# A change to a kernel

A Trainium2 kernel in raw Bass. Each change is traced through the code before it is run; then its result is given, and at the end why.

## The inputs

From the reference program:

~~~python
D_MODEL = 1024
BATCH = 1
SEQ = 512
DEPTH = 1
N_META = 16
ATT_HEADS = 4
ATT_HEAD_DIM = 64
ATT_V_DIM = 2 * ATT_HEAD_DIM
REC_HEADS = 4
REC_DK = 128
REC_DV = 128
ATT_WIDTH = ATT_HEADS * ATT_V_DIM
REC_WIDTH = REC_HEADS * REC_DV
MIX_WIDTH = ATT_WIDTH + REC_WIDTH
COL_SIZES = (
    ATT_HEADS * 2 * ATT_HEAD_DIM,
    ATT_HEADS * 2 * ATT_HEAD_DIM,
    ATT_WIDTH,
    REC_HEADS * REC_DK,
    REC_HEADS * REC_DK,
    REC_WIDTH,
    REC_WIDTH,
)
IN_COLS = sum(COL_SIZES)
SPLIT_POINTS = tuple(int(v) for v in np.cumsum(COL_SIZES)[:-1])
Q_BLOCK = 128
REC_CHUNK = 64
ROPE_THETA = 10000.0
PEER_HEADS = 8
PEER_QUERY_DIM = 256
N_KEYS = 128
N_EXPERTS = N_KEYS * N_KEYS
PEER_TOPK = 16
PEER_BLOCK = 128
EPS = 1e-6
CHUNK = 64
N_HEADS_SB = 8
HEAD_DIM_SB = 64
D_SB = N_HEADS_SB * HEAD_DIM_SB
N_GROUPS_SGU = 8
GROUP_DIM_SGU = 64
D_SGU = N_GROUPS_SGU * GROUP_DIM_SGU
SGU_CHUNK = 128
IN_WIDTHS = (D_SB, D_SB, D_SB, D_SB, D_SGU, D_SGU, D_SGU, D_MODEL, D_MODEL)
def setup_inputs(seed=0):
    out = dict(first_inputs(seed))
    for name, value in second_inputs(seed + 1).items():
        if name != "x":
            out[name + "_2"] = value
    return out
def setup_inputs(seed=0):
    import zlib
    import numpy as np
    out = dict(_drawn_inputs(seed))
    spreads = {}
    factors = {'rec_norm_w': 9.238,
     'diff_lambda_k2': 5.903,
     'diff_subln_w': 2.716,
     'sgu_ln_g_2': 3.324,
     'sgu_ln_b_2': 3.339,
     'b_spatial_2': 2.982,
     'diff_lambda_q1': 2.971,
     'ffn_norm_w': 3.597}
    for name, (base, spread) in spreads.items():
        noise = np.random.default_rng([zlib.crc32(name.encode()), seed]).standard_normal(out[name].shape)
        drawn = base * np.exp(spread * noise) if base else spread * noise
        out[name] = __import__('jax').numpy.asarray(drawn.astype(out[name].dtype))
    for name, factor in factors.items():
        out[name] = (out[name] * factor).astype(out[name].dtype)
    return out
~~~

## The kernel

This version passes the check below. Parts that the changes do not touch are left out, as marked.

~~~python
import math
from contextlib import ExitStack
import numpy as np
import concourse.bass as bass
from concourse import mybir
ALU = mybir.AluOpType
ACT = mybir.ActivationFunctionType
AXX = mybir.AxisListType.X
F32 = mybir.dt.float32
U32 = mybir.dt.uint32
I32 = mybir.dt.int32
P = 128
D = 1024
KT = D // P
SEQ = 512
NB = SEQ // P
NM = 16
T = NM + SEQ
W = 512
HA, DH = 4, 64
HR = 4
LEVELS = 7
HP = 8
NK = 128
TOP = 16
# ... lines 26 to 28 left out
BATCH = 2
PER_HEAD = TOP // BATCH
PER_BLOCK = HP * PER_HEAD
RING = 8
LEAD = 2
HEADS = NB * HP
# ... lines 35 to 41 left out
AREA = 16896
RA = RB = 3
NW = 4
TILE = KT * P
PRE = [(0,), (1,), (2, 3)]
# ... lines 47 to 52 stand in the diff
ROWS_2 = {"v2": 2, "za": 3, "ub": 4, "vb": 5, "zb": 6}
def heads_per_unit(b):
    return max(1, 4 // (b + 1)) if b != 2 else 1
def unit_heads(b, u):
# ... lines 57 to 62 left out
def pairs_of(steps, n=2):
    return [steps[i:i + n] for i in range(0, len(steps), n)]
def weave(chain, fill):
    rows, used = [], 0
    for r, row in enumerate(chain):
# ... lines 68 to 76 left out
    rows = [[] for _ in range(n)]
# ... lines 78 to 87 left out
def mixing_rows(g):
    n = 2 // len(g)
    rows = [[("n0", g[0])], [("norm1", g[0])] + [("n0", b) for b in g[1:]]] + [[("norm1", b)] for b in g[1:]]
    rows += pairs_of(tiles("rf", g), n)
    second = pairs_of(tiles("rq", g), n)
    second[0] = second[0] + [("lam",)] * (g == (0,)) + [("fs", g)]
# ... lines 94 to 110 left out
        last, every = 2 * (HA * (k + 1) - 1) + 3, 1 if b == g[-1] else 2
# ... lines 112 to 117 left out
def opening_rows():
# ... lines 119 to 122 left out
    rows = [[("n0", b)], [("norm1", b)], rf, [("fs", g)], rq[0:2], [("lam",)], rq[2:4], [("f", b)], [("fq", g)]]
# ... lines 124 to 128 left out
    rows += [[("r2", b), ("uw", b, 3), ("r3", b)], [("uv", b, 2), ("ut", b, 3)], [("uv", b, 3)], [("a1", b), ("a2", b), ("a3", b)]]
    return rows + [tiles("out", g, 0) + tiles("out", g, 1)]
def opening_keys():
# ... lines 132 to 143 stand in the diff
    return [("wq", b, i, t) for t in range(4)] + [("sc", b, i)]
def normal_rows2(b):
    return [[(name, b)] for name in ("n1", "m1", "n2", "n3")]
def second_rows(g):
    n = 2 // len(g)
    rows = shared(tiles("q2", g) + tiles("k2", g), 7 // n)
    for name in ("v2", "vb", "ub", "zb"):
# ... lines 151 to 154 left out
    gate = pairs_of(tiles("za", g), n)
# ... lines 156 to 160 left out
    for r, row in enumerate(att):
# ... lines 162 to 184 left out
def last_rows(b):
    g = (b,)
    rows = [[("n1", b), ("m1", b), ("n2", b), ("n3", b)], tiles("q2", g) + tiles("k2", g)]
    fill = [tiles(name, g) for name in ("v2", "vb", "ub", "zb", "za")]
# ... lines 189 to 192 left out
    for n in range(len(units) + 3):
        row = {4: [("fin", b - 1)], 5: [("fd", b - 1), ("store", b - 1)]}.get(n, [])
# ... lines 195 to 205 left out
def use(s):
# ... lines 207 to 209 left out
    nb = len(g) if isinstance(g, tuple) else 1
    meta = 1 if (g == 0 or g == (0,)) else 0
    if name in COLS_IN or name in COLS_2 or name == "wq":
        return 1, 0, 1
    if name in ROWS_IN or name in ROWS_2 or name in ("ga", "gb"):
# ... lines 215 to 227 stand in the diff
def tensor_work(s):
    if len(s) == 1:
        return 0
    name, g = s[0], s[1]
    nb = len(g) if isinstance(g, tuple) else 1
# ... lines 233 to 239 stand in the diff
    return {"norm1": 2, "n3": 2, "xt": 2, "rotk": nb, "rotq": nb, "lm": 2, "kdt": 1, "st": 3, "r3": 1, "a3": 1, "us": nk,
            "ut": nk / 4, "uv": nk / 4, "zs": nk / 2, "zt": 1, "zv": 1, "sg": 2, "yt": 2, "mt": 2}.get(name, 0)
LEAST = 3
TABLES = {ACT.Exp: "natural_log_exp_and_others", ACT.Ln: "natural_log_exp_and_others", ACT.Gelu: "gelu_and_others",
          ACT.Gelu_apprx_tanh: "gelu_apprx_tanh_and_others", ACT.Silu: "silu_and_others", ACT.Sigmoid: "sigmoid_and_others"}
def spread(rows, lo, hi, ticks):
    assert len(rows) <= hi - lo, (len(rows), lo, hi)
    work = [max(LEAST, sum(map(tensor_work, row))) for row in rows]
    done, at = 0, lo - 1
    for i, (row, w) in enumerate(zip(rows, work)):
# ... lines 250 to 252 left out
class Open:
    def __init__(self):
        self.chunk = self.scores = self.rows = False
    def now(self):
        return self.chunk or self.scores
    def add(self, s):
        if s[0] in ROWS_IN or s[0] in ROWS_2 or s[0] in ("ga", "gb"):
            self.chunk = s[-1] != 3
        elif s[0] in ("us", "ue"):
            self.scores = s[0] == "us"
        elif s[0] in ("zs", "zd"):
            self.rows = s[0] == "zs"
# ... lines 265 to 297 stand in the diff
            ticks[k][gaps[k][0]:gaps[k][0]] = steps
def make_plan():
    first = [("consts",)] + flat(opening_rows()) + opening_keys()
    n = NB * PER_BLOCK
    ticks = [[] for _ in range(n)]
    q3 = PER_BLOCK * 41 // 64
    spread(mixing_rows((1,)) + input_rows(1), 0, q3, ticks)
    spread(mixing_rows((2, 3)) + input_rows(2), q3, PER_BLOCK + q3 + 3, ticks)
    spread([[("ldpost",)], [], *normal_rows2(0)], PER_BLOCK + q3 + 5, 2 * PER_BLOCK, ticks)
    at = 2 * PER_BLOCK
    rows = input_rows(3) + [[], []]
    for i, row in enumerate(normal_rows2(1)):
# ... lines 310 to 328 left out
def ends():
    a, b, w, a_at, b_at, freed, loads = 0, 0, 0, {}, {}, [], []
    for s in PLAN:
# ... lines 332 to 335 left out
        if ut:
            loads.append(s)
            if ua:
                freed.append(("a", a))
            elif ub:
                freed.append(("b", b))
            else:
                w += 1
                freed.append(("w", w))
    return a_at, b_at, loads, freed
A_AT, B_AT, LOADS, FREED = ends()
# ... lines 347 to 355 stand in the diff
def last_tile(name, g, *more):
    return (name, g, *more, 3)
class Arena:
    def __init__(self, tensor, at, end):
        self.tensor, self.at, self.end = tensor, at, end
    def take(self, n):
        ap = self.tensor[:, self.at:self.at + n]
        self.at += n
        assert self.at <= self.end, (self.at, self.end)
        return ap
def cut(ap, *dims):
    names = "abcd"[:len(dims)]
    return ap.rearrange(f"p ({' '.join(names)}) -> p {' '.join(names)}", **dict(zip(names, dims)))
def build(nc, t, out):
    ctx = ExitStack()
    with ctx:
        def sb(name, words, dt=F32):
            return ctx.enter_context(nc.sbuf_tensor(name, [P, words], dt))
        def sem(name):
            return ctx.enter_context(nc.semaphore(name))
# ... lines 376 to 381 left out
        h1 = cut(sb("h1", NB * D)[:, :], NB, D)
        an = sb("an", D)[:, :]
# ... lines 384 to 387 left out
        sc = cut(sb("sc", 2 * W)[:, :], 2, W)
        xnT = cut(sb("xnT", KT * P)[:, :], KT, P)
        qp = cut(sb("qp", 4 * P)[:, :], 4, P)
# ... lines 391 to 396 left out
        ffnwT = small.take(KT)
# ... lines 398 to 409 left out
        rs = small.take(21)
# ... lines 411 to 448 left out
        S = p1.take(W)
# ... lines 450 to 485 left out
        p3 = Arena(area, 0, AREA)
        GM2 = max(len(g) for g in POST)
        k2T = cut(p3.take(4 * SEQ), 4, SEQ)
        v2 = cut(p3.take(NB * W), NB, W)
        lng = p3.take(W)
        lnb = p3.take(W)
# ... lines 492 to 500 stand in the diff
        soft = zone2[:, 4 * W:5 * W]
        rcs = zone2[:, 5 * W:6 * W]
        seg2 = zone2[:, 6 * W:7 * W]
        w2T = cut(zone2[:, 7 * W:9 * W], 2, W)
        ub = cut(zone2[:, 0:W * GM2], GM2, W)
        zb = cut(zone2[:, 2 * W:2 * W + W * GM2], GM2, W)
        yT_words = zone2[:, 0:KT * P * GM2]
# ... lines 508 to 513 stand in the diff
        ub_last, zb_last, vc_last, vq_last, up_last = (p4.take(W) for _ in range(5))
        ga_last, gb_last = cut(p4.take(2 * W), 2, W), cut(p4.take(2 * W), 2, W)
        yT_last, merged_last = p4.take(KT * P), p4.take(D)
        consts = sem("consts")
        meta_sums, meta_roots, meta_rows = sem("meta_sums"), sem("meta_roots"), sem("meta_rows")
        ld_x, ld_m, ld_c, ld_h = [sem("ld_x0"), sem("ld_x1")], sem("ld_m"), sem("ld_c"), sem("ld_h")
        ld_i, ld_k, ld_w = sem("ld_i"), sem("ld_k"), sem("ld_w")
        ld_f, ld_n, ld_p, ld_a, ld_l = sem("ld_f"), sem("ld_n"), sem("ld_p"), sem("ld_a"), sem("ld_l")
        w_full = [sem(f"w_full{i}") for i in range(NW)]
        w_done = sem("w_done")
        a_full, a_free = sem("a_full"), sem("a_free")
        b_full, b_free = sem("b_full"), sem("b_free")
        act_s, dve_s = sem("act_s"), sem("dve_s")
        rows_done = sem("rows_done")
        lam_sums, lam_exps = sem("lam_sums"), sem("lam_exps")
        f_sig, f_raw, g_done = sem("f_sig"), sem("f_raw"), sem("g_done")
        d_done, ex_done, x_ready = sem("d_done"), sem("ex_done"), sem("x_ready")
# ... lines 531 to 537 stand in the diff
        dots_ready, hid_ready, mix_ready = sem("dots_ready"), sem("hid_ready"), sem("mix_ready")
        y_free = sem("y_free")
        r1_done, h1_done = sem("r1_done"), sem("h1_done")
        l_ready, w_ready = sem("l_ready"), sem("w_ready")
        ln_r, ln_rt, ln_v = sem("ln_r"), sem("ln_rt"), sem("ln_v")
        y_ready = sem("y_ready")
        rf_done, fin_ready, stored = sem("rf_done"), sem("fin_ready"), sem("stored")
        block = ctx.enter_context(nc.Block())
        FIRST = (("ident", ident), ("normw", normw))
        CONSTS = (("lblog", lblog), ("lam_in", lam_in), ("recw", recw),
                  ("rotm", rotm), ("tri", tri),
                  ("sublnw", sublnw), ("iota", iota), ("token_mask", token_mask), ("stri", stri),
# ... lines 550 to 555 stand in the diff
            n = P * len(g) + (NM if g == (0,) else 0)
            return cut(aT_words[:, 0:KT * n], KT, n)
        def index2(b):
            return b - POST_OF[b][0]
        def attention_buffers(b):
            return (es, wts, wT, o_att[:, index(b), :]) if b else (es0, wts0, wT0, o_att0)
        def gate_of(b):
            return rec_gate[:, index(b), :] if b else gate0
        def normal(b):
            return an_next if index(b) else an
        def angles_from(g):
            return NM + P * g[0] if before(g) else 0
        def before(g):
            n = PRE.index(g)
# ... lines 570 to 575 stand in the diff
            if last:
                return fw, ld_f, 16
            if b == NB - 1:
                return uv_rows[:, (GATHERS - RING) % RING, 0:D], ld_l, 16
            return (norm_w, ld_n, 16) if b == NB - 2 else (norm_w, ld_p, 16 * POST_CONSTS)
        @block.sync
        def _(sp):
            n = 0
            def load_tile():
                nonlocal n
                if n >= NW:
                    kind, count = FREED[n - NW]
                    sp.wait_ge({"a": a_full, "b": b_full, "w": w_done}[kind], count)
                s = LOADS[n]
                if s[0] == "sc":
                    src, slot = t["skT"][s[2]], wbuf[:, n % NW, 0:W]
                elif s[0] == "s1":
                    src, slot = t["skT"][s[2]][:, 2 * P * s[3]:2 * P * (s[3] + 1)], wbuf[:, n % NW, 0:2 * P]
                else:
                    src, slot = t["wt"][tile_index(s)], wbuf[:, n % NW, :]
                sp.dma_start(slot, src).then_inc(w_full[n % NW], 16)
                n += 1
            def load_x(b):
                if b:
                    free = 0 if index(b) else ROW_BUFFER_FREE[("n0", b)]
                    sp.wait_ge(b_full, max(B_AT[("a3", before(GROUP_OF[b])[-1])], free))
                sp.dma_start(normal(b), t["x"][P * b:P * (b + 1), :]).then_inc(ld_x[index(b)], 16)
            def load_angles(g):
                at, end = angles_from(g), NM + P * (g[-1] + 1)
                if before(g):
                    sp.wait_ge(b_free, B_AT[("rotq", before(g))])
                for name, dst in (("cosT", cosT), ("sinT", sinT)):
                    sp.dma_start(dst[:, 0:end - at], t[name][:, at:end]).then_inc(ld_a, 16)
            def load_final_norm():
                sp.wait_ge(xn_done, NB)
                sp.dma_start(fw, t["finw"].broadcast_to([P, D])).then_inc(ld_f, 16)
            def load_block_norm():
                sp.wait_ge(b_full, B_AT[("ud", POST[0], 1, 1)])
                sp.dma_start(norm_w, t["finw1"].broadcast_to([P, D])).then_inc(ld_n, 16)
            def load_last_norm():
                sp.wait_ge(uv_free, GATHERS - RING + BATCH)
                sp.dma_start(uv_rows[:, (GATHERS - RING) % RING, 0:D], t["finw1"].broadcast_to([P, D])).then_inc(ld_l, 16)
            def load_residual(b):
                sp.dma_start(h1[:, b, :], t["x"][P * b:P * (b + 1), :]).then_inc(ld_h, 16)
            for s in PLAN:
                if s[0] == "n0":
                    load_x(s[1])
                    if s[1] == 0:
                        sp.dma_start(uv_rows[0:NM, RING - 1, 0:D], t["meta"]).then_inc(ld_m, 16)
                        for name, dst in FIRST:
                            sp.dma_start(dst, t[name]).then_inc(ld_i, 16)
# ... lines 627 to 631 left out
                elif s[0] == "ldpost":
                    sp.wait_ge(b_free, B_AT[("out", PRE[-1], 1, 3)])
                    sp.dma_start(lng, t["lng"].broadcast_to([P, W])).then_inc(ld_p, 16)
                    sp.dma_start(lnb, t["lnb"].broadcast_to([P, W])).then_inc(ld_p, 16)
                    sp.dma_start(wsT, t["wsT"]).then_inc(ld_p, 16)
                    sp.dma_start(norm_w, t["finw1"].broadcast_to([P, D])).then_inc(ld_p, 16)
# ... lines 638 to 643 left out
                elif s[0] == "store":
                    b = s[1]
                    sp.wait_ge(fin_ready, b + 1)
                    sp.dma_start(out[P * b:P * (b + 1), :], h1[:, b, :]).then_inc(stored, 16)
# ... lines 648 to 659 left out
        def _(pe):
            na, nb, nw, rows = [0], [0], [0], [0]
            open_banks = []
            def a_bank():
                n = na[0]
                if n >= RA:
                    pe.wait_ge(a_free, n - RA + 1)
                na[0] += 1
                return psum_a[n % RA]
            def b_bank():
# ... lines 670 to 679 left out
            def mm(o, l, r, start, stop):
                return nc.tensor.matmul(o, l, r, start=start, stop=stop, skip_group_check=True)
            def cols_tile(src, n):
                w = cut(tile(), KT, P)
                ps = a_bank()
                for k in range(KT):
                    last = mm(ps[:, 0:n], w[:, k, :], src[:, k, 0:n], k == 0, k == KT - 1)
                last.then_inc(a_full, 1)
# ... lines 688 to 705 left out
            def transposes(src, bank, full):
                for h in range(2):
                    ps = bank()
                    for k in range(4):
                        last = nc.tensor.transpose(ps[:, P * k:P * (k + 1)], src[:, P * (4 * h + k):P * (4 * h + k + 1)], ident)
                    last.then_inc(full, 1)
# ... lines 712 to 770 left out
            def mixed_rows(n, src):
# ... lines 772 to 775 left out
                last.then_inc(b_full, 1)
            def rotate(src, width):
                per = W // width
                for i in range(0, HA, per):
                    mm(b_bank()[:, :], rotm, src[:, i:i + per, :], True, True).then_inc(b_full, 1)
            def scores(b, hh):
                j = index(b)
                q = cut(qT_words[:, 0:HA * P * len(GROUP_OF[b])], HA, P * len(GROUP_OF[b]))
                pe.wait_ge(b_free, B_AT[("rotq", GROUP_OF[b])])
                end = NM + P * (b + 1)
                lo = NM if b == NB - 1 else 0
                for part in range(2):
# ... lines 788 to 790 left out
                    mm(ps[:, end - lo - P:end - lo], ident, tri, False, True).then_inc(a_full, 1)
                if lo:
                    mm(a_bank()[:, 0:2 * NM], q[:, hh, P * j:P * (j + 1)], k_meta[:, hh, :, :], True, True).then_inc(a_full, 1)
            def turned_weights(b, hh):
# ... lines 795 to 799 left out
                for i in range(b + 1):
                    if i == 3:
                        last.then_inc(a_full, 1)
# ... lines 803 to 805 left out
                last.then_inc(a_full, 1)
            def weighted_values(b, hh):
                pe.wait_ge(a_free, A_AT[("ut", b, hh)])
                ps = a_bank()
                c = slice(P * hh, P * (hh + 1))
                turned = attention_buffers(b)[2]
                mm(ps[:, 0:P], turned[0:NM, 0:P], v[0:NM, 4, c], True, False)
# ... lines 813 to 825 stand in the diff
                ps = a_bank()
                for k in range(2):
                    last = mm(ps[:, P * k:P * (k + 1)], qp[:, 2 * h + k, :], sk[:, k, :], True, True)
                last.then_inc(a_full, 1)
            def weighted_rows(k):
                b = k // PER_BLOCK
                first, final = k % PER_BLOCK == 0, (k + 1) % PER_BLOCK == 0
                if first:
                    if b:
                        pe.wait_ge(y_free, b)
                    pe.wait_ge(b_free, B_AT[("out", GROUP_OF[b], 1, 3)])
# ... lines 837 to 847 left out
            def stick_scores(b, u):
# ... lines 849 to 851 left out
                if u == 0 and b == g[0]:
                    pe.wait_ge(a_free, A_AT[("k2", g, 3)])
# ... lines 854 to 859 left out
                last.then_inc(b_full, 1)
            def turned_sticks(b, u, n):
# ... lines 862 to 865 left out
                last.then_inc(a_full, 1)
# ... lines 867 to 895 left out
            for s in PLAN:
# ... lines 897 to 904 left out
                elif name in COLS_IN:
                    g, i = s[1:]
                    if name == "rf" and i == 0:
                        pe.wait_ge(b_free, B_AT[("norm1", g[-1])])
# ... lines 909 to 920 left out
                elif name == "rotk":
                    g = s[1]
                    pe.wait_ge(a_free, A_AT[("ak", g, 3)])
                    pe.wait_ge(ld_c, LOADED_C)
                    rotate(kT[:, :, NM + P * g[0]:NM + P * (g[-1] + 1)], P * len(g))
                    if g[0] == 0:
                        mm(b_bank()[:, 0:HA * NM], rotm, kT[:, :, 0:NM], True, True).then_inc(b_full, 1)
                elif name == "rotq":
                    g = s[1]
                    pe.wait_ge(a_free, A_AT[("aq", g, 3)])
# ... lines 931 to 937 left out
                elif name == "out":
                    g, c, i = s[1:]
                    if c == 0 and i == 0:
# ... lines 941 to 952 stand in the diff
                    head_scores(*s[1:])
                elif name in COLS_2:
                    g, i = s[1:]
                    if name == "q2" and i == 0:
                        pe.wait_ge(b_free, B_AT[("n3", g[-1])])
                    cols_tile(cut(hT_words[:, 0:KT * P * len(g)], KT, P * len(g)), P * len(g))
# ... lines 959 to 964 left out
                elif name in ("ua", "ud"):
                    g, c, i = s[1:]
                    if c == 0 and i == 0:
                        pe.wait_ge(a_free, A_AT[("yt" if not is_last(g) else "yo" if name == "ua" else "yb", g[-1])])
                    src = yT_last if is_last(g) else yT_words[:, 0:KT * P * len(g)]
# ... lines 970 to 983 left out
                elif name == "yb":
                    pe.wait_ge(b_free, B_AT[("sg", s[1])])
# ... lines 986 to 989 left out
                elif name == "mt":
                    g = POST_OF[s[1]]
                    pe.wait_ge(b_free, B_AT[("ua" if is_last(g) else "ud", g, 1, 1)])
# ... lines 993 to 1001 left out
        def _(act):
# ... lines 1003 to 1008 left out
            def fn(dst, src, func, **more):
                if func in TABLES:
                    tables(func)
                return nc.scalar.activation(dst, src, func, **more)
            def bank():
                act.wait_ge(a_full, na[0] + 1)
                na[0] += 1
                return psum_a[(na[0] - 1) % RA]
# ... lines 1017 to 1020 left out
            def empty(dst, src, func=ACT.Copy, scale=1.0):
                fn(dst, src, func, scale=scale).then_inc(a_free, 1)
# ... lines 1023 to 1035 left out
            def take_cols(name, g, i):
# ... lines 1037 to 1041 left out
                if name in ("rf", "rq"):
                    dst = (rec_k if name == "rf" else rec_q)[:, 0:len(g), P * i:P * (i + 1)]
                    src = cut(ps[:, 0:n], len(g), P)
                elif name == "ak":
                    dst, src = kT[:, i, NM + P * g[0]:NM + P * g[0] + n], ps[:, 0:n]
                else:
                    dst, src = cut(qT_words[:, 0:HA * n], HA, n)[:, i, :], ps[:, 0:n]
# ... lines 1049 to 1061 left out
            def forget_gates(g):
# ... lines 1063 to 1066 left out
                fn(rec_k_words[:, 0:W * len(g)], rec_k_words[:, 0:W * len(g)], ACT.Sigmoid).then_inc(f_sig, 1)
            def queries(g):
                tables(ACT.Silu)
                act.wait_ge(a_free, A_AT[("rq", g, 3)])
                fn(rec_q_words[:, 0:W * len(g)], rec_q_words[:, 0:W * len(g)], ACT.Silu).then_inc(f_sig, 1)
            def attention_exps(b, hh):
# ... lines 1073 to 1078 left out
                lo = NM if b == NB - 1 else 0
                es = attention_buffers(b)[0]
                for part in range(2):
                    fn(es[:, part, lo:nk], bank()[:, 0:nk - lo], ACT.Exp, scale=DH ** -0.5, bias=nm[:, q, part:part + 1],
                       accum_out=rsum[:, q, part:part + 1]).then_inc(a_free, 1)
                if lo:
# ... lines 1085 to 1088 left out
                    last.then_inc(a_free, 1)
# ... lines 1090 to 1097 left out
            def head_roots(kind, b):
                tables(ACT.Exp)
                act.wait_ge(sums_done, SUMS_AT[("ra"[kind], b)])
                step(fn(hrs[:, kind, b, :], hss[:, kind, b, :], ACT.Ln, scale=1.0 / P, bias=eps))
                fn(hrs[:, kind, b, :], hrs[:, kind, b, :], ACT.Exp, scale=-0.5, bias=log08 if kind else 0.0)\
                    .then_inc(roots_done, 1)
            def expert_rows(b):
                tables(ACT.Exp)
                act.wait_ge(b_free, B_AT[("out", GROUP_OF[b], 1, 3)])
# ... lines 1107 to 1116 stand in the diff
                fn(xrep[0:TOK, b % 2, 1, :], xrep[TOK:P, b % 2, 1, :], ACT.Copy).then_inc(xr_ready, 1)
            def gate_exps(g):
                tables(ACT.Exp)
                act.wait_ge(gmax, g + 1)
                fn(gexps[:, g % 2, :], gexps[:, g % 2, :], ACT.Exp, accum_out=gsum[:, g % 2, 0:1]).then_inc(gexp, 1)
            def hidden(k):
# ... lines 1123 to 1125 left out
                fn(part, part, ACT.Gelu).then_inc(hid_ready, 1)
            def stick_logs(b, u):
# ... lines 1128 to 1132 left out
                if u == 0 and b == g[0] and not is_last(g):
                    act.wait_ge(b_free, B_AT[("sg", g[-1])])
                act.wait_ge(b_full, B_AT[("zs", b, u)])
# ... lines 1136 to 1139 left out
                fn(e, e, ACT.Ln, bias=1.0).then_inc(l_ready, 1)
            def stick_exps(b, u, n):
                tables(ACT.Exp)
                wide = heads_per_unit(b) * P * (b + 1)
                act.wait_ge(b_free, B_AT[("zs", b, u)])
                fn(ae[:, n % 2, 0:wide], zs[:, n % 2, 0:wide], ACT.Exp).then_inc(w_ready, 1)
            def take_stick_values(b, u):
                nh = heads_per_unit(b)
                first = unit_heads(b, u)[0]
# ... lines 1149 to 1165 left out
            for s in PLAN:
# ... lines 1167 to 1187 left out
                elif name == "f":
# ... lines 1189 to 1193 left out
                    fn(ex[:, 0:W], rec_k[:, index(b), :], ACT.Ln).then_inc(g_done, 1)
                elif name == "lx":
# ... lines 1196 to 1199 left out
                    fn(ex[:, 0:wide], ex[:, 0:wide], ACT.Exp).then_inc(ex_done, 1)
                elif name == "kd":
# ... lines 1202 to 1208 left out
                    fn(el, cum[:, P - 1::P], ACT.Exp).then_inc(ex_done, 1)
# ... lines 1210 to 1220 left out
                    take_turned(*s[1:])
                elif name == "uv":
                    b, hh = s[1:]
# ... lines 1224 to 1242 stand in the diff
                    b = s[1]
                    tables(ACT.Exp)
                    act.wait_ge(y_free, b + 1)
                    act.wait_ge(b_full, ROW_BUFFER_FREE[s])
                    root_mean(h1[:, b, :], an, 9 + b).then_inc(r1_done, 1)
                elif name == "n2":
# ... lines 1249 to 1251 left out
                    act.wait_ge(b_full, ROW_BUFFER_FREE[s])
                    step(root_mean(h1[:, b, :], an, 13 + b))
                    fn(an, h1[:, b, :], ACT.Copy, scale=rs[:, 13 + b:14 + b]).then_inc(rows_done, 1)
                elif name == "q2":
                    g, i = s[1:]
# ... lines 1257 to 1264 stand in the diff
                    act.wait_ge(ln_r, s[1] + 1)
                    step(fn(gst[:, 2, :], gst[:, 1, :], ACT.Ln, scale=1.0 / GC, bias=eps))
                    fn(gst[:, 2, :], gst[:, 2, :], ACT.Exp, scale=-0.5).then_inc(ln_rt, 1)
                elif name == "zs":
# ... lines 1269 to 1286 left out
                elif name in ("ga", "gb") and s[3] == 3:
                    g, c = s[1], s[2]
                    if c and not is_last(g):
                        act.wait_ge(b_free, B_AT[("ua" if name == "ga" else "ud", g, 0, 1)])
                    take_rows2(name, g, c)
                elif name == "fin":
                    b = s[1]
                    tables(ACT.Exp)
                    act.wait_ge(b_free, B_AT[("wo", POST_OF[b], 1, 3)])
                    root_mean(h1[:, b, :], merged[:, index2(b), :] if POST_OF[b] == POST[0] else merged_last, 17 + b).then_inc(rf_done, 1)
        @block.vector
        def _(dve):
            n_b, own, mixed, sticks = [0], [0], [0], [0]
            V = nc.vector
            def bank():
                dve.wait_ge(b_full, n_b[0] + 1)
                n_b[0] += 1
                return psum_b[(n_b[0] - 1) % RB]
            def emptied(ins):
                ins.then_inc(b_free, 1)
# ... lines 1307 to 1337 left out
            def weighted_columns(dst, n, weights):
                for h in range(2):
                    emptied(V.tensor_tensor(dst[:, 4 * h:4 * h + 4, :], cut(bank()[:, :], 4, P)[:, :, 0:n],
                                            weights[:, 4 * h:4 * h + 4].unsqueeze(2).broadcast_to([P, 4, n]), ALU.mult))
# ... lines 1342 to 1378 left out
            def level_inputs(b, q):
# ... lines 1380 to 1382 left out
                for i, half, pairs in level_spans(b, q):
                    e3, x3 = pairs(ex[:, W * i:W * (i + 1)]), pairs(x[:, i, :])
# ... lines 1385 to 1439 left out
            def rope(name, g):
                n = P * len(g)
                lo = NM + P * g[0]
                if name == "rotk":
                    dst, first = kT[:, :, lo:lo + n], 0 if g[0] == 0 else lo
                    whole = kT[:, :, first:lo + n]
                else:
                    dst = whole = cut(qT_words[:, 0:HA * n], HA, n)
                    first = lo
# ... lines 1449 to 1467 left out
            def attention_maxima(b, hh):
                n = HA * b + hh
                q, nk = n % 2, NM + P * (b + 1)
                first = A_AT[("us", b, hh)] - use(("us", b, hh))[0]
                dve.wait_ge(a_full, A_AT[("us", b, hh)])
                lo = NM if b == NB - 1 else 0
# ... lines 1474 to 1481 left out
            def attention_weights(b, hh):
                n = HA * b + hh
                q, nk = n % 2, NM + P * (b + 1)
                if n >= 2:
                    dve.wait_ge(a_free, A_AT[("uv", (n - 2) // HA, (n - 2) % HA)])
                dve.wait_ge(a_free, A_AT[("us", b, hh)])
# ... lines 1488 to 1499 left out
            def expert_rows(b):
                dve.wait_ge(xr_done, b + 1)
                dve.wait_ge(ld_w, 16)
                for m in range(TG):
                    tok = slice(TOK * m, TOK * (m + 1))
                    last = V.scalar_tensor_tensor(xrep[tok, b % 2, m, :], h1[tok, b, :], rs[tok, 5 + b:6 + b], fw[tok, :],
                                                  ALU.mult, ALU.mult)
# ... lines 1507 to 1514 stand in the diff
                        V.max_index(si[:, a, 0:8], sv[:, a, 0:8], rows[:, a, :])
                        last = V.match_replace(s2[:, a, :], sv[:, a, 0:8], rows[:, a, :], FMIN)
                    step(last)
# ... lines 1518 to 1540 left out
                elif part == 5:
# ... lines 1542 to 1553 left out
                    last.then_inc(idx_ready, 1)
                    dve.wait_ge(idx_ready, g + 1)
# ... lines 1556 to 1638 left out
            for s in PLAN:
# ... lines 1640 to 1654 left out
                elif name == "norm1":
# ... lines 1656 to 1660 left out
                    elif before(g):
                        dve.wait_ge(a_full, A_AT[("rg", before(g), 3)])
# ... lines 1663 to 1690 left out
                    attention_weights(*s[1:])
                elif name == "out" and s[3] == 3:
                    if s[2] == 0:
# ... lines 1694 to 1700 stand in the diff
                    take_sums(s[1])
                elif name == "m1":
                    b = s[1]
# ... lines 1704 to 1706 left out
                    V.scalar_tensor_tensor(h1[:, b, :], h1[:, b, :], rs[:, 9 + b:10 + b], weights, ALU.mult, ALU.mult)\
# ... lines 1708 to 1719 left out
                elif name == "ya":
                    b = s[1]
                    dve.wait_ge(a_free, A_AT[("zv", b, H2 // heads_per_unit(b) - 1)])
                    V.tensor_tensor(o2[:, index2(b), :], o2[:, index2(b), :], za[:, index2(b), :], ALU.mult).then_inc(y_ready, 1)
# ... lines 1724 to 1735 left out
        def _(pool):
            for n in range(GATHERS):
                if n % TOP == 0:
                    pool.wait_ge(idx_ready, n // TOP + 1)
# ... lines 1740 to 1763 left out
        elif name in ROWS_IN:
            out += by_rows(w_in, W * ROWS_IN[name])
        elif name in COLS_2:
            out += by_cols(w_in_2, W * COLS_2[name])
        elif name in ROWS_2:
# ... lines 1769 to 1838 left out
~~~

## The check

Each version is built for the chip and then run in the instruction-level simulator with its race detector on. The run must end, and the outputs must be finite and agree with the reference within bounds. A version can fail by a data race, a semaphore race, a deadlock, NaN or inf, wrong values, a read of memory that it has not written, or a refusal by the build. The simulator fills memory that was never written with NaN and refuses most reads of bytes that still belong to an earlier tile.

## Change 1, to the kernel above

~~~diff
--- before.py
+++ after.py
@@ -47,6 +47,8 @@
 POST = [(0, 1), (2,), (3,)]
 GROUP_OF = {b: g for g in PRE for b in g}
 POST_OF = {b: g for g in POST for b in g}
+KEYS = [0, 1, (2, 3)]
+KEYS_OF = {0: 0, 1: 1, 2: (2, 3), 3: (2, 3)}
 COLS_IN = {"rf": 4, "rq": 3, "ak": 1, "aq": 0}
 ROWS_IN = {"av": 2, "ri": 5, "rg": 6}
 COLS_2 = {"q2": 0, "k2": 1}
@@ -132,12 +134,14 @@
     def choose(hh, *parts):
         return [("tk", 0, hh, part) for part in parts]
     first, second = key_steps(0, 0)[0:3], key_steps(0, 0)[3:6]
-    steps = [("xn", 0), ("xs", 0), ("xt", 0), ("x2", 0)] + first + choose(0, 0, 1, 2, 3) + second + choose(0, 4, 5) + [("x3", 0)]
+    steps = [("xt", 0), ("xn", 0), ("x2", 0)] + first + choose(0, 0, 1, 2, 3) + second + choose(0, 4, 5) + [("x3", 0)]
     return steps + key_steps(0, 1) + choose(1, *range(6))
 def input_rows(b):
     if b == NB - 1:
-        return [[("xn", b)], [("x2", b)], [("x3", b)]]
-    return [[("xn", b)], [("x2", b), ("xs", b)], [("x3", b), ("xt", b)]]
+        return [[("x2", b)], [("x3", b)], []]
+    if b == NB - 2:
+        return [[("xn", b), ("xt", b)], [("x2", b), ("xn", b + 1)], [("x3", b), ("xt", b + 1)]]
+    return [[("xn", b)], [("x2", b)], [("x3", b), ("xt", b)]]
 def key_steps(b, i):
     if (b, i) == (0, 0):
         return [s for h in range(2) for s in (("wq", b, i, 2 * h), ("wq", b, i, 2 * h + 1), ("s1", b, i, h))]
@@ -215,13 +219,15 @@
         return ((nb + (meta if name in ("av", "ri") else 0)) if i == 3 else 0), 0, 1
     if name in ("out", "wo"):
         return 0, (nb if i == 3 else 0), 1
+    if name == "sc":
+        return nb, 0, 1
     if name in ("ua", "ud"):
         return 0, (nb if i == 1 else 0), 1
     b = g
     return {"norm1": (0, 2 + 2 * meta, 0), "rotk": (0, nb + meta, 0), "rotq": (0, nb, 0), "lm": (0, 2, 0),
             "kdt": (1 + meta, 0, 0), "st": (1, meta + (b != NB - 1), 0), "r3": (0, 1, 0), "a3": (0, 1, 0),
             "us": (3 if b == NB - 1 else 2, 0, 0), "ut": (2 if b == NB - 1 else 1, 0, 0), "uv": (1, 0, 0),
-            "xt": (0, 2, 0), "sc": (1, 0, 1), "s1": (1, 0, 1), "n3": (0, 2, 0), "zs": (0, 1, 0), "zt": (1, 0, 0), "zv": (1, 0, 0),
+            "xt": (0, 2, 0), "s1": (1, 0, 1), "n3": (0, 2, 0), "zs": (0, 1, 0), "zt": (1, 0, 0), "zv": (1, 0, 0),
             "sg": (0, 1, 0), "yt": (2, 0, 0), "yb": (1, 0, 0), "yo": (1, 0, 0), "mt": (2, 0, 0)}.get(name, (0, 0, 0))
 def flat(rows):
     return [s for row in rows for s in row]
@@ -233,7 +239,7 @@
     if name in COLS_IN or name in COLS_2:
         return KT * nb / 4
     if name in ("wq", "sc"):
-        return KT / 4
+        return KT * nb / 4
     if name in ROWS_IN or name in ROWS_2 or name in ("ga", "gb", "out", "wo", "ua", "ud"):
         return 2 * nb
     nk = 0 if isinstance(g, tuple) else g + 1
@@ -265,33 +271,33 @@
         elif s[0] in ("out", "wo", "ua", "ud"):
             self.rows = s[-1] != (3 if s[0] in ("out", "wo") else 1)
 def place_keys(ticks):
-    chunk, gaps, turns = Open(), [], []
+    chunk, gaps = Open(), []
     for row in ticks:
-        turns.append(not chunk.rows)
         free = [] if chunk.now() else [0]
         for i, s in enumerate(row):
             chunk.add(s)
             free += [] if chunk.now() else [i + 1]
         gaps.append(free[:1])
     work = [sum(map(tensor_work, row)) for row in ticks]
-    inputs_at = {s[1]: k for k, row in enumerate(ticks) for s in row if s[0] == "xt"}
+    inputs_at = {KEYS_OF[s[1]]: k for k, row in enumerate(ticks) for s in row if s[0] == "xt"}
     inputs_at[0] = 0
     chosen, last = [[] for _ in ticks], 0
-    for b in range(NB):
+    for g in KEYS:
+        b = g[0] if isinstance(g, tuple) else g
         for i in range(4):
             need = PER_HEAD * (HP * b + 2 * i - LEAD) - 1
             if need < 0:
                 continue
-            steps = ([("xs", b), ("xt", b)] if (b, i) == (NB - 1, 0) else []) + key_steps(b, i)
-            lo = max(last, inputs_at.get(b, 0) + 1, need - 2 * PER_HEAD + 1)
+            steps = key_steps(g, i)
+            lo = max(last, inputs_at[g] + 1, need - 2 * PER_HEAD + 1)
             for j, s in enumerate(steps):
                 end = lo + max(1, (need - lo) // (len(steps) - j))
-                spots = [k for k in range(lo, len(ticks)) if gaps[k] and (s[0] != "xt" or turns[k] and not gaps[k][0])]
+                spots = [k for k in range(lo, len(ticks)) if gaps[k]]
                 spots = [k for k in spots if k < end] or spots[:1]
                 k = min(spots, key=lambda k: work[k])
                 chosen[k].append(s)
                 work[k] += tensor_work(s)
-                lo = k + (s[0] in ("xs", "xt"))
+                lo = k
             last = lo
     for k, steps in enumerate(chosen):
         if steps:
@@ -347,9 +353,9 @@
 def row_buffer():
     free, last = {}, 0
     for s in PLAN:
-        if s[0] in ("n0", "xn", "xs", "n1", "n2"):
+        if s[0] in ("n0", "xn", "n1", "n2"):
             free[s] = last
-        elif s[0] in ("n3", "xt") or s[0] == "norm1" and s[1] == GROUP_OF[s[1]][0]:
+        elif s[0] == "n3" or s[0] == "norm1" and s[1] == GROUP_OF[s[1]][0]:
             last = B_AT[s]
     return free
 ROW_BUFFER_FREE = row_buffer()
@@ -492,9 +498,9 @@
         wsT = cut(p3.take(NG * P), NG, P)
         hT_words = p3.take(KT * P * GM2)
         q2_words = p3.take(4 * P * GM2)
-        o2 = cut(p3.take(W * GM2), GM2, W)
         vb = cut(p3.take(W * GM2), GM2, W)
-        za = cut(p3.take(W * GM2), GM2, W)
+        o2_za_words = p3.take(2 * W * GM2)
+        o2, za = cut(o2_za_words[:, 0:W * GM2], GM2, W), cut(o2_za_words[:, W * GM2:], GM2, W)
         zone2 = p3.take(9 * W)
         zs = cut(zone2[:, 0:2 * W], 2, W)
         ae = cut(zone2[:, 2 * W:4 * W], 2, W)
@@ -508,6 +514,9 @@
         merged = cut(zone2[:, 4 * W:4 * W + D * GM2], GM2, D)
         up_t = zone2[:, 8 * W:9 * W]
         norm_w = zone2[:, 0:D]
+        xn2T = cut(o2_za_words, KT, 2 * P)
+        qp2 = cut(zone2[:, 6 * W:8 * W], 4, 2 * P)
+        sc3 = [k2T[:, :, 2 * P:3 * P], cut(v2[:, 2, :], 4, P), k2T[:, :, 3 * P:], cut(v2[:, 3, :], 4, P)]
         sga = cut(q2_words, GM2, W)
         sgb = za
         p4 = Arena(ring, 2 * D, RING * 2 * D)
@@ -531,7 +540,7 @@
         kd_ready = sem("kd_ready")
         mx_done, wt_ready = sem("mx_done"), sem("wt_ready")
         sums_done, roots_done, mixrows = sem("sums_done"), sem("roots_done"), sem("mixrows")
-        xr_done, xs_done, xn_done, xr_ready = sem("xr_done"), sem("xs_done"), sem("xn_done"), sem("xr_ready")
+        xr_done, xn_done, xr_ready = sem("xr_done"), sem("xn_done"), sem("xr_ready")
         idx_ready, gmax, gexp = sem("idx_ready"), sem("gmax"), sem("gexp")
         uv_free = sem("uv_free")
         uv_full = [sem(f"uv_full{i}") for i in range(RING)]
@@ -550,6 +559,8 @@
                   ("normg2", normg2), ("ffnwT", ffnwT), ("bs", bs))
         LOADED_F, LOADED_C = 16 * len(FIRST), 16 * len(CONSTS)
         POST_CONSTS = 4
+        SCORES_READ = {("k2", POST[1]): HEADS - HP + 2, ("v2", POST[1]): HEADS - HP + 4,
+                       ("k2", POST[2]): HEADS - HP + 6, ("v2", POST[2]): HEADS}
         def index(b):
             return b - GROUP_OF[b][0]
         def inputs_of(g):
@@ -570,6 +581,8 @@
             return PRE[n - 1] if n else None
         def is_last(g):
             return g == POST[-1]
+        def key_inputs(b):
+            return xn2T[:, :, P * (b - 2):P * (b - 1)] if b >= 2 else xnT
         def gather_y(b):
             return SLOTS * (b + 1)
         def norm_weights(b, last):
@@ -813,13 +826,14 @@
                 for i in range(b + 1):
                     last = mm(ps[:, 0:P], turned[:, P * (i + 1):P * (i + 2)], v[:, i, c], False, i == b)
                 last.then_inc(a_full, 1)
-            def key_scores(b, i):
-                pe.wait_ge(a_free, A_AT[("wq", b, i, 3)])
+            def key_scores(g, i):
+                pe.wait_ge(a_free, A_AT[("wq", g, i, 3)])
                 sk = cut(tile()[:, 0:W], 4, P)
-                ps = a_bank()
-                for k in range(4):
-                    last = mm(ps[:, P * k:P * (k + 1)], qp[:, k, :], sk[:, k, :], True, True)
-                last.then_inc(a_full, 1)
+                for src in ((qp2[:, :, 0:P], qp2[:, :, P:]) if g == KEYS[-1] else (qp,)):
+                    ps = a_bank()
+                    for k in range(4):
+                        last = mm(ps[:, P * k:P * (k + 1)], src[:, k, :], sk[:, k, :], True, True)
+                    last.then_inc(a_full, 1)
             def head_scores(b, i, h):
                 pe.wait_ge(a_free, A_AT[("wq", b, i, 2 * h + 1)])
                 sk = cut(tile()[:, 0:2 * P], 2, P)
@@ -941,12 +955,13 @@
                         pe.wait_ge(b_free, max(B_AT[("a3", g[-1])], B_AT[("r3", g[-1])]))
                     rows_tile(inputs_of(g), g, i, 4, b_bank, b_full)
                 elif name == "xt":
-                    pe.wait_ge(xs_done, s[1] + 1)
-                    transposes(an, b_bank, b_full)
+                    pe.wait_ge(b_free, B_AT[("out", GROUP_OF[s[1]], 1, 3)])
+                    transposes(h1[:, s[1], :], b_bank, b_full)
                 elif name == "wq":
+                    both = s[1] == KEYS[-1]
                     if s[3] == 0:
-                        pe.wait_ge(b_free, B_AT[("xt", s[1])])
-                    cols_tile(xnT, P)
+                        pe.wait_ge(b_free, B_AT[("xt", s[1][-1] if both else s[1])])
+                    cols_tile(xn2T if both else xnT, 2 * P if both else P)
                 elif name == "sc":
                     key_scores(*s[1:])
                 elif name == "s1":
@@ -1107,10 +1122,6 @@
                 if ROW_BUFFER_FREE[("xn", b)]:
                     act.wait_ge(b_full, ROW_BUFFER_FREE[("xn", b)])
                 root_mean(h1[:, b, :], an, 5 + b).then_inc(xr_done, 1)
-            def normal_input(b):
-                act.wait_ge(xr_done, b + 1)
-                act.wait_ge(b_full, ROW_BUFFER_FREE[("xs", b)])
-                fn(an, h1[:, b, :], ACT.Copy, scale=rs[:, 5 + b:6 + b]).then_inc(xs_done, 1)
             def repeat_rows(b):
                 act.wait_ge(xn_done, b + 1)
                 fn(xrep[TOK:P, b % 2, 0, :], xrep[0:TOK, b % 2, 0, :], ACT.Copy)
@@ -1224,19 +1235,25 @@
                     empty(attention_buffers(b)[3][:, P * hh:P * (hh + 1)], bank()[:, 0:P], scale=rr[:, hh % 2, 0:1])
                 elif name == "xn":
                     expert_rows(s[1])
-                elif name == "xs":
-                    normal_input(s[1])
                 elif name == "x3":
                     repeat_rows(s[1])
                 elif name == "wq":
-                    empty(qp[:, s[3], :], bank()[:, 0:P])
+                    if s[1] == KEYS[-1]:
+                        empty(qp2[:, s[3], :], bank()[:, 0:2 * P])
+                    else:
+                        empty(qp[:, s[3], :], bank()[:, 0:P])
                 elif name == "s1":
-                    empty(sc[:, 0, 2 * P * s[3]:2 * P * (s[3] + 1)], bank()[:, 0:2 * P])
+                    act.wait_ge(xr_done, 1)
+                    empty(sc[:, 0, 2 * P * s[3]:2 * P * (s[3] + 1)], bank()[:, 0:2 * P], scale=rs[:, 5:6])
                 elif name == "sc":
-                    ci = 4 * s[1] + s[2]
+                    b = s[1][0] if s[1] == KEYS[-1] else s[1]
+                    ci = 4 * b + s[2]
+                    act.wait_ge(xr_done, KEYS[-1][-1] + 1 if s[1] == KEYS[-1] else b + 1)
                     if ci >= 2:
                         act.wait_ge(idx_ready, 2 * ci - 2)
-                    empty(sc[:, ci % 2, :], bank()[:, :])
+                    empty(sc[:, ci % 2, :], bank()[:, :], scale=rs[:, 5 + b:6 + b])
+                    if s[1] == KEYS[-1]:
+                        empty(sc3[s[2]], cut(bank()[:, :], 4, P), scale=rs[:, 6 + b:7 + b])
                 elif name == "tk" and s[3] == 4:
                     gate_exps(HP * s[1] + s[2])
                 elif name == "n1":
@@ -1257,8 +1274,12 @@
                     empty(cut(q2_words[:, 0:4 * P * len(g)], 4, P * len(g))[:, i, :], bank()[:, 0:P * len(g)], scale=DH2 ** -0.5)
                 elif name == "k2":
                     g, i = s[1:]
+                    if i == 0 and g != POST[0]:
+                        act.wait_ge(idx_ready, SCORES_READ[("k2", g)])
                     empty(k2T[:, i, P * g[0]:P * (g[-1] + 1)], bank()[:, 0:P * len(g)])
                 elif name in ROWS_2 and s[2] == 3:
+                    if s[0] == "v2" and s[1] != POST[0]:
+                        act.wait_ge(idx_ready, SCORES_READ[("v2", s[1])])
                     take_rows2(s[0], s[1])
                 elif name == "ln":
                     tables(ACT.Exp)
@@ -1507,8 +1528,10 @@
                 last.then_inc(xn_done, 1)
             def top_part(g, part):
                 rows = cut(sc[:, g // 2 % 2, 2 * NK * (g % 2):2 * NK * (g % 2 + 1)], 2, NK)
+                if g // HP == NB - 1:
+                    rows = sc3[g % HP // 2][:, 2 * (g % 2):2 * (g % 2) + 2, :]
                 if part == 0:
-                    dve.wait_ge(a_free, A_AT[("s1", 0, 0, g) if g < 2 else ("sc", g // HP, g % HP // 2)])
+                    dve.wait_ge(a_free, A_AT[("s1", 0, 0, g) if g < 2 else ("sc", KEYS_OF[g // HP], g % HP // 2)])
                     V.max(sv[:, 0, 0:8], rows[:, 0, :])
                     step(V.max(sv[:, 1, 0:8], rows[:, 1, :]))
                     for a in range(2):
@@ -1694,7 +1717,7 @@
                         dve.wait_ge(ld_h, 16 * (s[1][-1] + 1))
                     add_rows(s, lambda b: h1[:, b, :])
                 elif name == "xt":
-                    weighted_columns(xnT, P, ffnwT)
+                    weighted_columns(key_inputs(s[1]), P, ffnwT)
                 elif name == "x2":
                     expert_rows(s[1])
                 elif name == "take":
~~~

### Trace

1. Hunks in order.
 - `KEYS`, `KEYS_OF`: blocks 2 and 3 share key steps.
 - `opening_keys`, `input_rows`: `xs` vanishes; `xt` reads unscaled rows. `xn`,3 moves beside block 2's inputs.
 - `use`, `tensor_work`: `sc` takes nb A banks.
 - `place_keys`: loops over `KEYS`; `turns` and late `xs`/`xt` go.
 - `row_buffer`: `xs` and `xt` are no longer tracked users of `an`.
 - Arena: o2 and za become one range; `xn2T`, `qp2`, `sc3` are views.
 - Semaphore `xs_done` is removed; `SCORES_READ` and `key_inputs` are added.
 - PE: `key_scores` over one or two sources, `xt` from h1, `wq` from `xn2T`.
 - ACT: `normal_input` removed; scales rs[5+b] on evacuation; new waits on idx_ready before k2 and v2.
 - DVE: `top_part` reads `sc3` for heads 24 to 31; `xt` writes `key_inputs`.

2. Shapes. o2_za_words is 2*512*2 = 2048 words and xn2T is 8*256 = 2048, a fit. The arena takes the same total as before. qp2 is 4*256 = 1024 words in zone2[6W:8W]. Each sc3 view is 4 by 128. The second source of `sc` uses qp2[:, :, P:], 128 columns, and one bank holds 512 fp32. These shapes close.

3. Bank counts. `wq` for (2,3) gives `use` (1,0,1) and one cols_tile of 256 columns: one A bank, one tile. `sc` for (2,3) gives nb = 2 A banks; PE takes two and ACT empties two, in the same order. `xt` still makes two B banks, emptied by the two loop trips of `weighted_columns`. Counts agree.

4. Is the unscaled path the same value? Projection and key scores are linear in the row, and the row scale rs[:, 5+b] falls on the token partition of the scores. For block 3, b = 2 gives rs[:, 8:9], the 6+b column. ACT waits xr_done 1 for `s1`, b+1 or 4 for `sc`, and `xn` precedes in the plan. Values agree.

5. Does PE read h1 too early in `xt`? It waits `b_free` at `B_AT[("out", GROUP_OF[..],1,3)]`, the DVE add that completes h1. A later write, `m1` on DVE, follows DVE's own evacuation of the `xt` banks. Closed by that b_full wait.

6. sc3 lifetimes. i = 0 holds heads 24 and 25, and k2 of (2,) waits idx_ready 26. i = 1 holds 26, 27, and v2 waits 28. i = 2: 30. i = 3: 32. Each threshold equals the last head plus one. Whether the plan puts head 27's selection before v2 of (2,) rests on lines left out of make_plan. The same goes for xn2T and qp2 against the first writes of za, o2, seg2 and w2T for POST[0]; those orders are not printed.

7. The row buffer `an`. Accessors after the change: SP loads x[b] into it in `load_x` for index(b) = 0, ACT `xn` writes it as the scratch output of `root_mean(h1[:, b, :], an, 5 + b)`, PE reads it at norm1 and n3. Question: what now holds the load for a later n0 behind the scratch write of an earlier `xn`? In `load_x`: `free = ... ROW_BUFFER_FREE[("n0", b)]`, then `sp.wait_ge(b_full, max(B_AT[("a3", ...)], free))`. Before, `last` advanced at `xt`, whose transposes waited on xs_done, and `xs` followed `xn` on ACT. After, `last` advances only at norm1 of a group's first block and at n3.

8. First case, n0 of block 1 after `xn`,0. free is now B_AT of norm1 for block 0, and the a3 count is also earlier than `out`, hence earlier than `xn`,0. Yet opening keys lie between: wq and s1 tiles whose loads on SP wait on A banks four tiles back. The tile for sc (0,1) waits for wq (0,1,0), A use 7 of this run, which needed earlier evacuations by ACT, after `xn`,0. If SP issues those loads in plan order, this case is ordered indirectly.

9. Second case, n0 of block 2. index(2) = 0, so the target is `an`. The plan's first spread is `mixing_rows((1,)) + input_rows(1)` over ticks 0 to 41: it ends [xn 1], [x2 1], [x3 1, xt 1]. The next spread begins at tick q3 = 64*41//64 = 41, with ("n0", 2) first. None of the three input rows uses a weight tile. Keys of block 1 start at inputs_at[1]+1 or later, so at most a step or so can fall before tick 41, and its load waits on a tile four back, an `out` tile of block 1.

10. So the waits SP has met at n0,2 are: b_full at a3 of block 1, b_full at norm1 (1,), and weight-tile waits reaching only `out` of (1,). ACT's `xn`,1 itself starts after `b_free` at out (1,),1,3, later than all of these. Neither side waits for the other: `xn`,1 waits b_full at the norm1 count only. SP may put x[2] into `an` while, or before, ACT writes its squares there.

11. Is there another link? xr_done and xn_done are waited by SP only in load_final_norm at NB. load_x is the first call of the n0 branch, so the angle wait on rotq comes after or is earlier in time. The Trainium skill's DMA page says any semaphore wait sits on the issuing sequencer before dispatch, so without one the transfer proceeds. No printed line closes this.

12. Damage, if the DMA lands first: norm1 of block 2 would read squares of h1[1]. The detector would see the unordered write pair in any case.

13. Weighing. Shapes, counts, scaling and the sc3 thresholds hold; plan-dependent reuse is open. The missing edge between `xn`,1 and the load of x[2] follows from the removed `xt` entry in row_buffer and is met early, in the first third of the plan. The forecast is an unordered pair of writes to `an`.

Verdict before the run: it fails with a data race (chance of passing: 13 in 100).

### Result

The version failed with a data race.

~~~text
RaceCondition: Single-core race (core 0)
WRITE(an) without proper synchronization with prior op WRITE(an) that updates ld_x0 to 48, but this WRITE only waited on ld_x0 >= 32. The prior op is SDMA packets on HWDGE queue of SP (qSPDynamicHW) engines 0,1,2,3,4,5,6,7,8,9,10,11,12,13,14,15 (#120 on engine 0).
Prior Instruction I-266 :  SP DMACopy wait:S[b_full]>=38 out=[dt.float32@an_set:[[1024, 128], [1, 1024]]] in=[dt.float32@in_x_set+262144:[[1024, 128], [1, 1024]]] queue=qSPDynamicHW mode=Copy oob_is_err=True cce_op=AluOpType.bypass single_packet=False ant_dge_precooked=True  update:S[ld_x0]+=16
Current Instruction I-6047 : ACT Activation wait:S[b_full]>=25 out=[dt.float32@an_set:[[1024, 128], [1, 1024]], dt.float32@small_set+326:[[1176, 128], [1, 1]]] in=[dt.float32@h1_set+1024:[[4096, 128], [1, 1024]], 0, 1, 0] func=ActivationFunctionType.Square  update:S[act_s]++1
~~~

## Trying a fix

Step 9 found it: `ld_x0` 48 is x[2]'s load, which waited `b_full>=38`; `h1_set+1024` is `xn`,1's Square, with `b_full>=25`. The load needs `xr_done`, which follows that Square. The same wait replaces step 8's indirect order for x[1].

~~~diff
--- before.py
+++ after.py
@@ -613,4 +613,6 @@
                     free = 0 if index(b) else ROW_BUFFER_FREE[("n0", b)]
                     sp.wait_ge(b_full, max(B_AT[("a3", before(GROUP_OF[b])[-1])], free))
+                    if not index(b):
+                        sp.wait_ge(xr_done, b)
                 sp.dma_start(normal(b), t["x"][P * b:P * (b + 1), :]).then_inc(ld_x[index(b)], 16)
             def load_angles(g):
~~~

Loads of x[1] and x[2] into `an` now wait for `xr_done` 1 and 2, so each follows the earlier `xn` scratch write. Both `xn` steps precede those loads in the plan, and `xn`,1 needs only earlier weight tiles, so a deadlock is unlikely. No space or bank count moves. The remaining risk is a hidden second fault: reuse of `xn2T`, `qp2` and `sc3` rests on plan lines left out. Chance of passing: 73 in 100.

The patched version passed the check.

The run confirms the race is gone and no deadlock followed; the version was not run on a chip. The wait is a cure: it puts back the order that the dropped `xt` entry gave, now through `xr_done`. "`xn`,1 needs only earlier weight tiles" and `xr_done` following the Square likely hold, but rest on left-out lines.

## Why change 1 failed

The deciding rule is that a DMA and an engine instruction that write the same bytes of one buffer need an edge between them, even where the first one's values are scratch; the message itself applies it. What protected the load before was `ROW_BUFFER_FREE[("n0", 2)]`, then the `b_full` count of `xt` 1, whose transposes waited on `xs_done`.

On a chip harm is to be expected: the Trainium skill's SBUF page gives DMA and engines separate ports that cannot contend, so by inference no port holds one write behind the other, and squares may replace x[2] or mix with it (not run).

The trace in hindsight. The trace's forecast was right. Steps 7, 9 and 10 decided it: the removed `xt` update in `row_buffer`, then `xn` 1 against the load of x[2].

Step 11 is false in "xr_done and xn_done are waited by SP only in load_final_norm": that function waits `xn_done` alone, and no printed SP line of the failing version waits `xr_done`. The conclusion stands. Step 7's list of accessors of `an` is incomplete: ACT's `n1` and `n2` also write it, which does not touch the pair in the message.

Step 8 leans on SP's tile order, and step 9 on where `spread` puts the rows; both are left out. The message settles step 9's case. It does not report step 8's case, which the patched version's wait covers as well. The patched version's pass also found no fault in the reuse of `xn2T`, `qp2` and `sc3` that step 6 left open; on a chip this is not run.

To carry over. When a change lets a stage read another buffer and so drops its entry from a reuse table, check each remaining reader and writer of the old buffer, scratch writes included: the dropped count may have been the only thing that held the next load behind it.
